# A change to a kernel

A Trainium2 kernel in raw Bass. Each change is traced through the code before it is run; then its result is given, and at the end why.

## The inputs

From the reference program:

~~~python
D_MODEL = 1024
BATCH = 1
SEQ = 512
DEPTH = 2
GRID_W = 64
N_MEM = 256
HEAD_DIM = 64
N_BRANCH = 4
BRANCH_WIDTH = D_MODEL // N_BRANCH
IN_WIDTH = 9 * BRANCH_WIDTH
RET_HEADS = BRANCH_WIDTH // HEAD_DIM
RET_CHUNK = 128
ROPE_THETA = 10000.0
POOL_WINDOWS = (2, 4, 8, 16)
POOL_GROUPS = len(POOL_WINDOWS)
POOL_GROUP_DIM = BRANCH_WIDTH // POOL_GROUPS
NA_HEADS = BRANCH_WIDTH // HEAD_DIM
NA_WIN_ROWS = 8
NA_WIN_COLS = 16
NA_QBLOCK_COLS = 16
NA_KBLOCK_COLS = 2 * NA_QBLOCK_COLS
MEM_HEADS = BRANCH_WIDTH // HEAD_DIM
FF_HIDDEN = -(-8 * D_MODEL // (3 * 256)) * 256
NEG_INF = -1e30
EPS = 1e-6
MEM_LEN = 256
NORM_EPS = 1e-6
BLOCK = 128
SWA_HEADS = 8
SWA_KV_HEADS = 2
SWA_WINDOW = 128
MLA_HEADS = 8
MLA_Q_RANK = 384
MLA_KV_RANK = 256
MLA_NOPE_DIM = 64
MLA_ROPE_DIM = 32
MLA_V_DIM = 64
A_Q = SWA_HEADS * HEAD_DIM
A_KV = SWA_KV_HEADS * HEAD_DIM
EVEN_IN = A_Q + 2 * A_KV + MLA_Q_RANK + MLA_KV_RANK + MLA_ROPE_DIM
DIL_HEADS = D_MODEL // HEAD_DIM
X_HEADS = 4
def setup_inputs(seed=0):
    out = dict(first_inputs(seed))
    for name, value in second_inputs(seed + 1).items():
        if name != "x":
            out[name + "_2"] = value
    return out
def setup_inputs(seed=0):
    import zlib
    import numpy as np
    out = dict(_drawn_inputs(seed))
    spreads = {}
    factors = {'norm_mem_g': 8.0,
     'ret_norm_g': 6.57,
     'pool_scale': 4.115,
     'na_q_norm_g': 8.0,
     'na_k_norm_g': 8.0,
     'na_rpb': 8.0,
     'mem_q_norm_g': 8.0,
     'mem_k_norm_g': 8.0,
     'norm_ffn_g': 2.91,
     'l0_mix_norm_2': 8.0,
     'l0_sinks_2': 64.0,
     'l0_q_norm_2': 8.0,
     'l0_kv_norm_2': 8.0,
     'l0_x_norm_2': 8.0,
     'l0_mem_norm_2': 8.0,
     'l0_ffn_norm_2': 8.0,
     'l1_mix_norm_2': 8.0,
     'l1_x_norm_2': 8.0,
     'l1_mem_norm_2': 8.0,
     'l1_ffn_norm_2': 25.116,
     'final_norm_2': 7.848}
    for name, (base, spread) in spreads.items():
        noise = np.random.default_rng([zlib.crc32(name.encode()), seed]).standard_normal(out[name].shape)
        drawn = base * np.exp(spread * noise) if base else spread * noise
        out[name] = __import__('jax').numpy.asarray(drawn.astype(out[name].dtype))
    for name, factor in factors.items():
        out[name] = (out[name] * factor).astype(out[name].dtype)
    return out
~~~

## The kernel

This version passes the check below. Parts that the changes do not touch are left out, as marked.

~~~python
from contextlib import ExitStack, contextmanager
import numpy as np
import concourse.bass as bass
from concourse import mybir
F32 = mybir.dt.float32
F32R = mybir.dt.float32r
I32 = mybir.dt.int32
ACT = mybir.ActivationFunctionType
ALU = mybir.AluOpType
AX_X = mybir.AxisListType.X
P = 128
D = 1024
S = 512
# ... lines 14 to 27 left out
NEG = -1e30
# ... lines 29 to 62 left out
CREDIT = {"pd_done": RD, "sq_used": 2, "acc_part": 2, "qk_full": 2, "e_full": 0, "pv_done": 2}
# ... lines 64 to 70 left out
    def take(self, name):
        i = self.n.get(name, 0)
        self.n[name] = i + 1
        return i
# ... lines 75 to 100 left out
class Signalled:
    def __init__(self, ins, order):
        self.ins, self.order = ins, order
    def then_inc(self, sem, by):
        self.ins.then_inc(sem, by)
        self.order.last, self.order.item = sem, None
        self.order.count(sem)
    def release(self, pa_done, i):
        self.ins.then_inc(pa_done[i % RA], 1)
        self.order.last, self.order.item = pa_done[i % RA], i
class InOrder:
    def __init__(self, eng, counts, nc):
        self.eng, self.counts, self.last, self.item = eng, counts, None, None
# ... lines 114 to 120 left out
    def wait(self):
        if self.last and self.item is not None:
            self.eng.wait_ge(self.last, self.counts.bank(self.item)[1])
# ... lines 124 to 129 left out
    def tensor_tensor(self, *args):
        self.wait()
        return Signalled(self.vector.tensor_tensor(*args), self)
# ... lines 133 to 153 left out
class Phase:
    def __init__(self, kind, pairs, out, params=None, layer=0):
        self.kind, self.pairs, self.out, self.params, self.layer = kind, pairs, out, params or {}, layer
        self.blocks = ((0, 2), (1,), (3,)) if kind in ("dil", "mla") else ((0, 1), (2, 3))
# ... lines 158 to 164 left out
    def q_slot(self, p, j):
        if self.kind == "na":
            return 2 + p % 2
        return 2 * ((p + 1) % 2) + j if self.kind == "mla" else p % 2
    def k_slot(self, p, j):
        if self.kind == "mla":
            return 2 * ((p + 1) % 2) + j
        if self.kind == "na":
            return 2 + p % 2
        return p if self.kind == "mem" else p % 2
    def key_tiles(self, i):
        if self.kind in ("dil", "mla"):
# ... lines 177 to 190 left out
    def values(self, vbuf, p, j, kt):
        if self.kind == "dil":
# ... lines 193 to 202 left out
    def pieces(self):
        return {"dil": ("Cq", "Ck", "Cv", "Tv")}[self.kind]
RET, LAT = Phase("ret", 2, 0), Phase("latents", 1, 0)
CROSS = Phase("cross", 4, 4)
# ... lines 207 to 230 left out
def front(mem, na):
    beside = [
        [(mem, 0, "Dl"), (mem, 1, "Nk"), (na, 0, "Nq"), (na, 0, "Ck"), (na, 0, "Cv"), (na, 0, "Nk")],
        [(na, 0, "Tv"), (na, 1, "Cq"), (RET, 0, "G"), (na, 1, "Ck"), (na, 1, "Nq"), (RET, 0, "D")],
# ... lines 235 to 237 left out
        [(na, 1, "Cv")],
        [(na, 1, "Tv"), (RET, 1, "Cg")],
        [(RET, 0, "Cv"), (RET, 0, "Cp")],
        [(RET, 0, "Tv"), (RET, 1, "Cv"), (RET, 2, "D")],
        [(RET, 1, "Tv"), (RET, 1, "Cp"), (RET, 2, "X"), (RET, 3, "D")],
# ... lines 243 to 266 left out
    after = {2: [(LAT, 1, "Ws")], 5: [(mla, 2, "Ws")], 6: [(mla, 1, "Ws")],
             9: [(mla, 0, "Ws")], 12: [(mla, 1, "Ws")]}
    return one_run((swa, mla), beside, after)
def one_run(phases, beside, after=None):
    tiles = [(ph, p, a) for ph in phases for p in range(ph.pairs) for a in range(len(ph.tiles))]
    for s in range(0, len(tiles) + 4, 2):
# ... lines 273 to 276 left out
        for one in beside[s // 2]:
            yield ("piece", *one)
        for what, behind in (("T", 2), ("O", 4)):
# ... lines 280 to 282 left out
        for one in (after or {}).get(s // 2, ()):
            yield ("piece", *one)
# ... lines 285 to 291 left out
def schedule(ph):
    n = len(ph.tiles)
    total = ph.pairs * n
    for s in range(0, total + 4, 2):
        p, a = divmod(s, n)
        if s < total:
            for what in "SN":
                for one in (a, a + 1):
                    yield what, ph, p, one
            if a == 0 and p:
                yield "piece", ph, p, "Tv"
            if p + 1 < ph.pairs:
                for what in (("Cq",), ("Ck",), ("Cv",))[a // 2]:
                    yield "piece", ph, p + 1, what
        else:
            yield "piece", ph, (s - total) // 2, "Begin"
        for what, behind in (("T", 2), ("O", 4)):
            for one in (s - behind, s - behind + 1):
                if 0 <= one < total:
                    yield (what, ph, *divmod(one, n))
def build(nc, dram):
    ctx = ExitStack()
    with ctx:
# ... lines 315 to 329 left out
        rx = sb("rx", [P, S])
        pair2 = sb("pair2", [P, 2, S])
# ... lines 332 to 336 left out
        qbuf, kbuf = qk[:, 0:4], qk[:, 4:8]
# ... lines 338 to 354 left out
        latent_root = (qbuf[:, 3], vbuf[:, S:2 * S])
        mem_sq = b_all[:, KT + 4:KT + 8].rearrange("p a n -> p (a n)").rearrange("p (k n) -> p k n", n=MEM)
        mem_temps = (kbuf[:, 3, 0:MEM], kbuf[:, 3, MEM:2 * MEM])
# ... lines 358 to 367 left out
        latent_sq = (vbuf[:, 2 * S:3 * S], vbuf[:, 3 * S:4 * S], qbuf[:, 2])
# ... lines 369 to 396 left out
        pa_done = [sem(f"pa_done{b}") for b in range(RA)]
        pd_full, pd_done = sem("pd_full"), sem("pd_done")
        sq_full, sq_used = sem("sq_full"), sem("sq_used")
        qk_full = sem("qk_full")
# ... lines 401 to 426 left out
        sx_full = sem("sx_full")
        acc_part = sem("acc_part")
        acc_used = sem("acc_used")
        late = sem("late")
        ac, dc = sem("ac"), sem("dc")
# ... lines 432 to 524 left out
        def _(pe):
# ... lines 526 to 564 left out
            def linear(bank, src=H, k_n=KT, k_0=0, width=S, slot=None, w_0=0, hold=None, waits=None):
                s = next_chunk() if slot is None else slot
# ... lines 567 to 643 left out
            def stream_norm(final=False):
                n.take("acc_used")
                bank = bank_a()
                split, summed = n.last("split_full"), n.last("acc_part")
                last = n.n["acc_part"] - 1
                squared = n.at("sx_full", last)
                def sum_up():
                    pe.wait_ge(acc_part, summed - 1)
                    mm(bank[:, :], ones, acc, start=True, stop=False)
                    pe.wait_ge(sx_full, squared)
                    mm(bank[:, :], ones, pair2[:, last % 2], start=False, stop=True).then_inc(acc_used, 1)
                if final:
                    sum_up()
                else:
                    n.late_split, n.sum_up = split, sum_up
            n.ready = {}
            n.latents = {}
            def piece(ph, p, what):
                if what in ("Cq", "Ck"):
                    linear(bank_a()).then_inc(cdone, 1)
                    if ph.kind not in ("na", "mem"):
                        n.ready[ph.kind, p] = n.take("qk_full")
# ... lines 666 to 678 left out
                elif what == "Begin":
                    pe.wait_ge(*n.po_release[0])
                    if ph.kind == "dil":
# ... lines 682 to 687 left out
                elif what == "Cv":
# ... lines 689 to 699 left out
                elif what == "Kr":
                    pe.wait_ge(columns_full, 1)
                    linear(bank_a()).then_inc(cdone, 1)
                    n.take("qk_full")
# ... lines 704 to 745 left out
                elif what in ("Nq", "Nk"):
                    n.ready[ph.kind, p] = n.take("qk_full")
# ... lines 748 to 753 left out
                elif what == "Tv":
# ... lines 755 to 765 left out
                elif what == "Cm":
# ... lines 767 to 770 left out
                    for j in range(2):
                        linear(bank_a(), H, 3, 4, slot=s, w_0=3 * j).then_inc(latent_q, 1)
                        n.ready[ph.kind, p] = n.take("qk_full")
# ... lines 774 to 776 left out
            def attend(ph):
                for what in ph.pieces():
                    piece(ph, 0, what)
                run(schedule(ph))
            def run(steps):
                base, asked, two = {}, [], []
                for what, ph, p, a in steps:
                    if what == "piece":
                        piece(ph, p, a)
# ... lines 786 to 788 left out
                    if what == "S":
                        if a == 0:
                            if (ph.kind, p) in n.ready:
                                pe.wait_ge(qk_full, n.at("qk_full", n.ready.pop((ph.kind, p))))
# ... lines 793 to 798 left out
                        keys = band_keys[r] if ph.kind == "swa" else kbuf[r, ph.k_slot(p, j)]
                        one = []
                        for q, i, k0, kn, at in parts:
                            c0 = ROWS * NA_FIRST[i] if ph.kind == "na" else k0 * P
                            one.append((bank[:, at:at + kn * P], qbuf[r, ph.q_slot(p, j), P * i:P * i + P],
# ... lines 804 to 858 left out
            def retention():
                item = {}
                for i in range(2 * ST + 1):
                    if i < 2 * ST:
                        p, kt = divmod(i, ST)
                        if kt == 0:
                            pe.wait_ge(qk_full, n.at("qk_full", n.ready.pop(("ret", p))))
                        for j in range(2):
                            bank = bank_d()
                            item[i, j] = n.n["pd_done"] - 1
                            n.take("pd_full")
                            r = slice(HD * j, HD * j + HD)
                            mm(bank[:, :], kbuf[r, p, P * kt:P * kt + P], qbuf[r, p], start=True, stop=True)\
# ... lines 872 to 874 left out
                    if i >= 1:
# ... lines 876 to 878 left out
                        pe.wait_ge(pd_done, n.at("pd_done", item[i - 1, 1]))
# ... lines 880 to 884 left out
            def beside_ret(what, p):
                if what == "Z":
                    piece(RET, p, "Z")
# ... lines 888 to 916 left out
            def ffn(last=False, memory2_next=False):
                stream_norm()
# ... lines 919 to 943 left out
            def gates():
                for b in range(4):
                    piece(RET, b, "Z")
# ... lines 947 to 951 left out
                for m in range(KT):
# ... lines 953 to 960 left out
                    if m + 2 < KT:
                        for b in range(4):
                            piece(RET, b, "Z")
                for m in range(KT):
                    n.take("split_full")
            def cross_attention(ph):
# ... lines 967 to 972 left out
                for what, k in cross_steps(ph.layer):
# ... lines 974 to 988 left out
                    elif what == "S":
                        for item in (("Cq", p), ("K", p)):
                            if item in ready:
                                wait_read(pe, n, ready.pop(item))
                        bank = bank_d()
                        n.take("pd_full")
                        keys = kbuf[:, p, 0:MEM] if ph.layer else early_keys[:, p]
                        for q in range(2):
                            i = 2 * half + q
                            ins = mm(bank[:, MEM * q:MEM * q + MEM], qbuf[:, p, P * i:P * i + P], keys,
# ... lines 999 to 1035 left out
            for l in range(2):
                stream_norm()
                for m in range(KT):
                    n.take("split_full")
                mem, na = Phase("mem", 2, 6), Phase("na", 2, 4)
                for k, one in enumerate(before_front(mem, na, l)):
# ... lines 1042 to 1046 left out
                    piece(*one)
                assert n.n.get("pd_done", 0) % RD == 0
                run(front(mem, na))
# ... lines 1050 to 1053 left out
            stream_norm()
            linear(bank_a()).then_inc(cdone, 1)
            n.take("qk_full")
            swa, mla = Phase("swa", 4, 0), Phase("mla", 4, 4)
            piece(swa, 0, "Cq")
            piece(swa, 0, "Cv")
            piece(LAT, 3, "L")
            piece(swa, 0, "Tv")
            run(second(swa, mla))
# ... lines 1063 to 1078 left out
            def cross_and_ffn(cross, last=False):
                stream_norm()
# ... lines 1081 to 1084 left out
            stream_norm()
            attend(Phase("dil", 8, 0))
# ... lines 1087 to 1092 left out
            cross_and_ffn(Phase("cross", 4, 4, layer=1), True)
            stream_norm(True)
        @block.scalar
        def _(act):
# ... lines 1097 to 1099 left out
            def chain(ins):
                ins.then_inc(ac, 1)
                act.wait_ge(ac, n.at("ac", n.take("ac")))
# ... lines 1103 to 1113 left out
            def take_a(out, fn=ACT.Copy, by_chunk=True, view=None, **kw):
# ... lines 1115 to 1117 left out
                src = pa[i % RA][:, :] if view is None else view(pa[i % RA])
# ... lines 1119 to 1149 left out
            def stream_norm():
                i = n.take("pa_done")
                act.wait_ge(acc_used, n.at("acc_used", n.take("acc_used")))
                root_and_square(rx[:, :], pair2[:, 1], pa[i % RA][:, :], 1.0 / D)
# ... lines 1154 to 1181 left out
            def head_root(user, width=S):
                n.rooted.append(user)
                if len(n.rooted) > 2 and n.rooted[-3] is not None:
                    act.wait_ge(qk_full, n.at("qk_full", n.rooted[-3]))
# ... lines 1186 to 1204 left out
            def piece(ph, p, what):
                if what in ("Cq", "Ck"):
                    if (ph.kind, p, what) == ("na", 0, "Cq"):
                        n.unsquared = not_here()
                    elif ph.kind in ("na", "mem"):
                        wait_read(act, n, not_here())
                        square(qbuf[:, ph.q_slot(p, 0)] if what == "Cq" else kbuf[:, ph.k_slot(p, 0)])
# ... lines 1212 to 1216 left out
                elif what == "Km":
                    wait_read(act, n, not_here())
                    square(kbuf[:, p, 0:MEM], MEM)
# ... lines 1220 to 1235 left out
                elif what in ("Cv", "Cp"):
# ... lines 1237 to 1239 left out
                elif what in ("Nq", "Nk"):
                    if (ph.kind, p, what) == ("mem", 1, "Nk"):
                        wait_read(act, n, n.unsquared)
                        square(qbuf[:, 2])
# ... lines 1244 to 1253 left out
                elif what == "Tv" and ph.kind == "swa":
                    take_a(band_values, by_chunk=False)
                elif what == "Tv" and ph.kind != "na":
                    take_a(vbuf[:, (p % 2) * 512:(p % 2) * 512 + 512], by_chunk=False)
                elif what == "Tv":
# ... lines 1259 to 1267 left out
                elif what == "Rc":
                    act.wait_ge(qk_full, n.at("qk_full", n.latents["key"]))
                    for k in range(1, 4):
                        load(kbuf[HD:96, k], kbuf[HD:96, 0], kr_full)
# ... lines 1272 to 1291 left out
                elif what == "Cm":
# ... lines 1293 to 1299 left out
                    f(kbuf[0:HD, ph.k_slot(p, 0)], bank[0:HD, :], ACT.Copy).then_inc(kcopy, 1)
                    n.take("kcopy")
                    f(kbuf[0:HD, ph.k_slot(p, 1)], bank[HD:P, :], ACT.Copy).release(pa_done, i)
# ... lines 1303 to 1305 left out
            def attend(ph):
                for what in ph.pieces():
                    piece(ph, 0, what)
                run(schedule(ph))
            def run(steps):
                banks = 0
                for what, ph, p, a in steps:
                    tiles = len(ph.tiles)
                    if what == "piece":
                        if a == "Tv" and ph.kind == "dil" and p >= 2:
                            act.wait_ge(pv_done, n.at("pv_done", n.first_pv + tiles * (p - 1) - 1))
                        if a == "Cm" and p >= 2:
                            act.wait_ge(m_full, n.at("m_full", n.first_m + tiles * (p - 1) - 1))
                        piece(ph, p, a)
                        continue
                    j, blocks = ph.tiles[a]
                    if what == "S":
                        if (p, a) == (0, 0):
                            n.first_pv, n.first_m = n.n.get("pv_done", 0), n.n.get("e_full", 0)
                        g = n.take("e_full")
                        act.wait_ge(m_full, n.at("m_full", g))
                        bare = ph.kind == "mem"
                        src = pd[banks % RD] if bare else pr[:, g % 5]
                        banks += 1
                        for q, i, k0, kn, at in ph.parts(blocks):
                            c = 2 * (g % 4) + q
                            ins = f(pr[:, g % 5, at:at + kn * P], src[:, at:at + kn * P], ACT.Exp, bias=nm[:, c:c + 1],
                                    scale=1.0 if bare else -1.0, accum_out=ls[:, c:c + 1])
                            if ph.kind == "swa":
                                ins = f(es[:, c:c + 1], col("b0_sink", p + 4 * j), ACT.Exp, bias=nm[:, c:c + 1])
                        ins.then_inc(e_full, 1)
                    elif what == "T":
                        g = n.take("tile_t")
                        act.wait_ge(pv_done, n.free("pv_done", g + n.pv_off, 2))
                        wide = ph.width(blocks)
                        take_a(pt[:, (g + n.pv_off) % 2, 0:wide], by_chunk=False, view=lambda b: b[:, 0:wide])
                    elif what == "O":
                        o = n.take("pv_done")
                        if a == tiles - 1:
                            act.wait_ge(pv_done, n.at("pv_done", o))
                            if ph.kind == "na":
                                hi(by_column_group(b_hi[:, ph.out + p]),
                                   po[p % 2][:, :].rearrange("p (g r c) -> p g r c", r=ROWS, c=GC))
                            else:
                                hi(b_hi[:, ph.out + p], po[p % 2][:, :])
# ... lines 1351 to 1365 left out
            def beside_ret(what, p):
                if what in ("Z", "X"):
                    piece(RET, p, what)
# ... lines 1369 to 1393 left out
            def ffn(next_name=None, between=None):
                stream_norm()
# ... lines 1396 to 1414 left out
            def gates(l):
                for b in range(4):
                    piece(RET, b, "Z")
# ... lines 1418 to 1427 left out
                for m in range(KT):
                    n.take("cdone")
                    if m + 2 < KT:
                        for b in range(4):
                            piece(RET, b, "Z")
# ... lines 1433 to 1442 left out
            def cross_attention(ph, name):
                if ph.layer:
                    memory_norm(name)
                stream_norm()
# ... lines 1447 to 1485 left out
            for l in range(2):
                memory_norm(f"a{l}_mem", range(0 if l else 3, KT))
                stream_norm()
# ... lines 1489 to 1494 left out
                mem, na = Phase("mem", 2, 6), Phase("na", 2, 4)
                for k, one in enumerate(before_front(mem, na, l)):
                    if l == 0 and k == 3:
                        exact_root(rm_a, full_a(False), MEM, kept=mem_temps[0])
                    piece(*one)
# ... lines 1500 to 1502 left out
                run(front(mem, na))
# ... lines 1504 to 1535 left out
            stream_norm()
# ... lines 1537 to 1541 left out
            swa, mla = Phase("swa", 4, 0), Phase("mla", 4, 4)
            piece(swa, 0, "Cq")
            piece(swa, 0, "Cv")
            piece(LAT, 3, "L")
            piece(swa, 0, "Tv")
            run(second(swa, mla))
# ... lines 1548 to 1553 left out
            def cross_and_ffn(l):
                cross_attention(Phase("cross", 4, 4, layer=l), f"b{l}_mem")
                half_residual(f"b{l}_ffn")
                ffn(None if l else "b1_mix")
            load(tabs[:], dram["tabs"][:, 0:512], aux_in[5])
            cross_and_ffn(0)
            stream_norm()
            attend(Phase("dil", 8, 0))
            load_mem("mem2")
            residual(True, "b1_x")
            cross_and_ffn(1)
            stream_norm()
            for k in range(KT):
                act.wait_ge(t_full, n.at("t_full", n.take("t_full")))
                act.dma_start(dram["out"][k], mrg[:, k]).then_inc(out_in, 16)
            act.wait_ge(out_in, 16 * KT)
        @block.vector
        def _(dve):
            n = Counts()
            v = InOrder(dve, n, nc)
            def chain(ins):
                ins.then_inc(dc, 1)
                dve.wait_ge(dc, n.at("dc", n.take("dc")))
            def full_d(by_chunk):
                i = n.take("pd_done")
                if by_chunk:
                    dve.wait_ge(cdone, n.last("cdone"))
                else:
                    dve.wait_ge(pd_full, n.at("pd_full", n.take("pd_full")))
                return i
            def to_t(make, width=S):
                g = n.take("t_full")
                make(t[:, g % 2, 0:width]).then_inc(t_full, 1)
                return g
            def lo(dst, src, hi_tile):
                g = n.take("split_full")
                dve.wait_ge(hi_full, n.at("hi_full", g))
                v.tensor_tensor(dst, src, hi_tile.bitcast(F32), ALU.subtract).then_inc(split_full, 1)
            def lo_t(k, g, dst=None, width=S):
                d_lo, d_hi = dst or (b_lo, b_hi)
                lo(d_lo[:, k], t[:, g % 2, 0:width], d_hi[:, k])
            def wait_root():
                dve.wait_ge(rs_full, n.at("rs_full", n.take("rs_full")))
            def scaled(out, src, gain, r):
                return v.scalar_tensor_tensor(out, src, gain, r, ALU.mult, ALU.mult)
            def exact_root(r, width=S, kept=mean, step=correction, end=None):
                wait_root()
                a, c = kept[:, 0:width], step[:, 0:width]
                chain(v.scalar_tensor_tensor(c, r, -0.5, a, ALU.mult, ALU.mult))
                chain(v.tensor_tensor(c, c, r, ALU.mult))
                ins = v.scalar_tensor_tensor(r, c, 1.5, r, ALU.add, ALU.mult)
                if end:
                    ins.then_inc(end, 1)
                else:
                    chain(ins)
            def memory_norm(name):
                dve.wait_ge(aux_in[6], 16 * (n.take("mem_in") + 1))
                for k in range(KT):
                    g = n.take("split_full")
                    dve.wait_ge(hi_full, n.at("hi_full", g))
                    v.scalar_tensor_tensor(mn_lo[:, k], mraw[:, k], col(name, k), mn_hi[:, k].bitcast(F32), ALU.mult,
                                           ALU.subtract).then_inc(split_full, 1)
            def of_memory(dst, rm):
                n.take("cdone")
# ... lines 1618 to 1625 stand in the diff
                    .release(pa_done, i)
                chain(v.scalar_tensor_tensor(rx[:, :], pair2[:, 0], 1.5, rx[:, :], ALU.add, ALU.mult))
            def clear_sum():
                chain(v.memset(po[0][:, :], D * EPS / P))
            def remainder(m, name):
                g = n.take("split_full")
                dve.wait_ge(hi_full, n.at("hi_full", g))
                v.scalar_tensor_tensor(h_lo[:, m], x[:, m], col(name, m), h_hi[:, m].bitcast(F32), ALU.mult,
                                       ALU.subtract).then_inc(split_full, 1)
            def prepare(m, name=None, split=True):
                if split:
                    remainder(m, name)
                i = n.take("acc_part")
                if m == KT - 1:
                    return v.give(acc_part)
                dve.wait_ge(sx_full, n.at("sx_full", i))
                if m == KT - 2 and n.n.get("acc_used"):
                    dve.wait_ge(acc_used, n.last("acc_used"))
                v.tensor_tensor(acc if m == KT - 2 else po[0][:, :], po[0][:, :], pair2[:, i % 2], ALU.add)\
                    .then_inc(acc_part, 1)
            def late_a(dst):
                dve.wait_ge(cdone, n.last("cdone"))
                i = n.take("pa_done")
                n.take("late")
                v.tensor_tensor(dst, pa[i % RA][:, :], rx[:, :], ALU.mult).then_inc(late, 1)
            def rooted(dst, grouped=False, scale=None):
                n.take("cdone")
                dve.wait_ge(cdone, n.last("cdone"))
                i = n.take("pa_done")
                src, root = pa[i % RA][:, :], rx[:, :]
                if grouped:
                    src, root = by_column_group(src), by_column_group(root)
                    dst = dst.rearrange("p (g r c) -> p g r c", r=ROWS, c=GC)
                if scale is None:
                    ins = v.tensor_tensor(dst, src, root, ALU.mult)
                else:
                    ins = v.scalar_tensor_tensor(dst, src, scale, root, ALU.mult, ALU.mult)
                ins.release(pa_done, i)
            def roped(out, scale=1.0, with_root=True, parts=pair2, turns=rope):
                n.take("qk_full")
                n.take("cdone")
                dve.wait_ge(cdone, n.last("cdone"))
                i = n.take("pa_done")
                chain(v.scalar_tensor_tensor(parts[:, 0], pa[i % RA][:, :], scale, turns[:, 0], ALU.mult, ALU.mult))
                for at in range(0, P, 32):
                    rows, other = slice(at, at + 32), slice(at ^ 32, (at ^ 32) + 32)
                    ins = v.scalar_tensor_tensor(parts[rows, 1], pa[i % RA][other, :], scale, turns[rows, 1], ALU.mult,
                                                 ALU.mult)
                ins.release(pa_done, i)
                if not with_root:
                    return v.tensor_tensor(out, parts[:, 0], parts[:, 1], ALU.add)
                chain(v.tensor_tensor(parts[:, 0], parts[:, 0], parts[:, 1], ALU.add))
                return v.tensor_tensor(out, parts[:, 0], rx[:, :], ALU.mult)
            def roped_columns(out, rows, scale=1.0):
                n.take("qk_full")
                i = n.take("pa_done")
                last = slice(HD, 96)
                chain(v.scalar_tensor_tensor(out[rows], pa[i % RA][rows, :], scale, rope[rows, 2], ALU.mult, ALU.mult))
                v.scalar_tensor_tensor(pair2[last, 1], pa[i % RA][96:P, :], scale, rope[96:P, 3], ALU.mult, ALU.mult)\
                    .release(pa_done, i)
                return v.tensor_tensor(out[last], out[last], pair2[last, 1], ALU.add)
            n.latent = None
# ... lines 1688 to 1690 left out
            def head_normed(out, gain, width=S):
                n.take("qk_full")
# ... lines 1693 to 1696 left out
                v.scalar_tensor_tensor(out, rope[:, 3, 0:width], 1.5, out, ALU.subtract, ALU.mult).then_inc(qk_full, 1)
# ... lines 1698 to 1700 left out
            def piece(ph, p, what):
                if what in ("Cq", "Ck"):
                    if ph.kind in ("na", "mem"):
                        rooted(qbuf[:, ph.q_slot(p, 0)] if what == "Cq" else kbuf[:, ph.k_slot(p, 0)],
                               ph.kind == "na")
                    else:
                        out = qbuf[:, ph.q_slot(p, 0)] if what == "Cq" else kbuf[:, ph.k_slot(p, 0)]
                        roped(out, 0.125 if what == "Cq" and ph.kind in ("dil", "swa") else 1.0, ph.kind == "ret",
                              t if ph.kind == "ret" else pair2, rooted_turns if ph.kind == "swa" else rope)\
                            .then_inc(qk_full, 1)
                elif what == "Ws":
                    pass
                elif what == "Cv":
                    rooted(turned, ph.kind == "na")
                elif what == "Km":
                    of_memory(kbuf[:, p, 0:MEM], rm_a)
# ... lines 1717 to 1737 left out
                    rooted(flat(p, 0, S))
                    n.pool_item.append(n.n["pa_done"] - 1)
                elif what == "Tv":
                    note_a(2 if ph.kind == "na" else 1)
                elif what == "Nq":
                    head_normed(qbuf[:, ph.q_slot(p, 0)], ph.params["q"])
                elif what == "Nk":
                    wide = MEM if ph.kind == "mem" else S
                    head_normed(kbuf[:, ph.k_slot(p, 0), 0:wide], ph.params["k"], wide)
                elif what in ("Md", "Rc"):
                    pass
                elif what == "Mk":
                    chain(v.tensor_copy(rm_x, rm_early))
                elif what == "Kx":
                    of_memory(early_keys[:, p], rm_early)
                elif what == "L":
                    rooted(crope[:, p])
                elif what == "Kr":
                    n.take("cdone")
                    dve.wait_ge(cdone, n.last("cdone"))
                    rows = slice(HD, 96)
                    chain(roped_columns(kbuf[:, 0], rows))
                    v.tensor_tensor(kbuf[rows, 0], kbuf[rows, 0], rx[rows, :], ALU.mult).then_inc(qk_full, 1)
                elif what in ("Qs", "Vs"):
                    pass
                elif what in ("Q", "V"):
                    note_a()
                elif what in ("NQ", "NV"):
                    if what == "NV" or p == 0:
                        wait_root()
                    if what == "NQ":
                        tiles, r, up, out = range(p, min(p + 1, 3)), latent_root[0], 4, (h_lo, h_hi)
                        before = n.latent
                    else:
                        tiles, r, up, out = range(3, 5), latent_root[1], 3, (b_lo, b_hi)
                        before = None
                    for k in tiles:
                        gain = col("b0_qn", k) if k < 3 else col("b0_kvn", k - 3)
                        one = k + up, to_t(lambda o: scaled(o, crope[:, k], gain, r)), out
                        if before:
                            lo_t(*before)
                        before = one
                    if what == "NV" or not tiles:
                        lo_t(*before)
                    else:
                        n.latent = before
                elif what == "U":
                    if p:
                        n.take("cdone")
                    note_a(2)
                elif what == "A":
                    i = n.take("pa_done")
                    if p % 2:
                        n.take("cdone")
                        dve.wait_ge(cdone, n.last("cdone"))
                    else:
                        dve.wait_ge(half_full, p // 2 + 1)
                    v.tensor_tensor(x[:, p], x[:, p], pa[i % RA][:, :], ALU.add).release(pa_done, i)
                elif what == "Cg":
                    rooted(silu[:, p])
                elif what == "Cm":
                    n.take("cdone")
                    for j in range(2):
# ... lines 1801 to 1810 stand in the diff
                    if what == "piece":
                        piece(ph, p, a)
                        continue
                    j, blocks = ph.tiles[a]
                    if what == "S":
                        g = gs[ph.kind, p, a] = n.take("m_full")
                        d = full_d(False)
                        bank, c = pd[d % RD], 2 * (g % 4)
                        if ph.kind == "mem":
                            v.tensor_reduce(nm[:, c:c + 2], bank[:, :].rearrange("p (q k) -> p q k", q=2), AX_X, ALU.max,
                                            negate=True).then_inc(m_full, 1)
                            continue
                        if ph.kind == "na" and (p, a) == (0, 0):
                            dve.wait_ge(aux_in[0], 16 * (ph.layer + 1))
                        for q, i, k0, kn, at in ph.parts(blocks):
                            w = kn * P
                            if ph.kind in ("dil", "mla"):
                                bias = tabs[:, S - w:S]
                            elif ph.kind == "swa":
                                bias = band[:, 256 - w:256]
                            else:
                                bias = nabias[:, 2 * p + j, 256 * i:256 * i + 256]
                            least = nsink[:, p + 4 * j:p + 4 * j + 1] if ph.kind == "swa" else 3.0e38
                            ins = v.tensor_tensor_reduce(pr[:, g % 5, at:at + w], bank[:, at:at + w], bias, -1.0, least,
                                                         ALU.add, ALU.min, nm[:, c + q:c + q + 1])
                        ins.then_inc(pd_done, 1)
                        dve.wait_ge(pd_done, n.at("pd_done", d))
                        v.give(m_full)
                    elif what == "N":
                        g = gs[ph.kind, p, a]
                        cols = slice(2 * (g % 4), 2 * (g % 4) + len(blocks))
                        dve.wait_ge(e_full, n.at("e_full", g))
                        if ph.kind == "mem":
                            v.give(pd_done)
                        if ph.kind == "swa":
                            chain(v.tensor_tensor(ls[:, cols], ls[:, cols], es[:, cols], ALU.add))
                        chain(v.reciprocal(rl[:, cols], ls[:, cols]))
                        for q, i, k0, kn, at in ph.parts(blocks):
                            c, part = cols.start + q, pr[:, g % 5, at:at + kn * P]
                            ins = v.tensor_scalar(part, part, rl[:, c:c + 1], None, ALU.mult)
                        ins.then_inc(n_full, 1)
                    elif what == "T":
                        note_a()
                    elif what == "O":
                        o = n.take("pv_done")
                        if a == len(ph.tiles) - 1:
                            mine, high, low = po[p % 2][:, :], b_hi[:, ph.out + p], b_lo[:, ph.out + p]
                            if ph.kind == "na":
                                mine = mine.rearrange("p (g r c) -> p g r c", r=ROWS, c=GC)
                                high, low = by_column_group(high), by_column_group(low)
                            lo(low, mine, high)
            def decay_table(k):
                p, j = divmod(k, 2)
                if k == 0:
                    dve.wait_ge(aux_in[2], 16 * (n.take("distances") + 1))
                out = dtab[k][:, 0:DELTA]
                part = out if k < 3 else kbuf[:, 2:4].rearrange("p a n -> p (a n)")[:, 0:DELTA]
                chain(v.tensor_scalar(part, distance, lg[:, 3, 2 * p + j:2 * p + j + 1], None, ALU.mult))
                v.scalar_tensor_tensor(out, distance, lg[:, 4, 4 + 2 * p + j:5 + 2 * p + j], part,
                                       ALU.mult, ALU.min).then_inc(dt_part, 1)
            def retention(l):
                first = n.n["pv_done"]
# ... lines 1873 to 1915 left out
            def pool_steps(l):
# ... lines 1917 to 1920 left out
                acc = [kbuf[:, 2:4].rearrange("p a n -> p (a n)"), qbuf[:, 2:4].rearrange("p a n -> p (a n)")]
# ... lines 1922 to 1978 left out
            def ffn(next_name, between=None, beside=None):
                stream_norm()
                for number, g in enumerate(GROUPS):
                    def up(j):
# ... lines 1983 to 1991 left out
                        v.tensor_tensor(t[:, tt % 2], t[:, tt % 2], rx[:, :], ALU.mult).then_inc(t_full, 1)
# ... lines 1993 to 2040 left out
            def cross_attention(ph, name):
                if ph.layer:
                    memory_norm(name)
                stream_norm()
                gs = {}
                for what, k in cross_steps(ph.layer):
                    p, half = divmod(k, 2)
                    if what == "Cq":
                        rooted(qbuf[:, k], scale=float(P) ** -0.5)
                    elif what == "K":
                        of_memory(kbuf[:, k, 0:MEM], rm_x)
# ... lines 2052 to 2083 left out
            dve.sem_inc(qk_full, 2)
# ... lines 2085 to 2124 left out
                    yield chain(v.tensor_tensor(mem2_flat[:, 0:wide], mem2_flat[:, 0:wide], mem2_flat[:, wide:2 * wide],
                                                ALU.add))
                yield v.tensor_tensor(mem2_flat[:, 0:MEM], mem2_flat[:, 0:MEM], mem2_flat[:, MEM:2 * MEM], ALU.add)\
                    .then_inc(mem2_sum, 1)
            clear_sum()
            for k in range(KT):
                dve.wait_ge(x_in[k], 16)
                remainder(k, "a0_mix")
            for k in range(KT):
                if k == KT - 1:
                    v.wait()
                prepare(k, split=False)
            for l in range(2):
                memory_norm(f"a{l}_mem")
                stream_norm()
                if l == 0:
                    dve.wait_ge(rope_in, 16)
                if l:
                    dve.wait_ge(root_back, 16)
                mem = Phase("mem", 2, 6, {"q": sgain[:, 2 * l + 1:2 * l + 2], "k": col(f"a{l}_mk")})
                na = Phase("na", 2, 4, {"q": sgain[:, 2 * l:2 * l + 1], "k": col(f"a{l}_nak")}, l)
                n.pool, n.pool_item = pool_steps(l), []
                for k, one in enumerate(before_front(mem, na, l)):
                    if l == 0 and k == 3:
                        note_a()
                        exact_root(rm_a, MEM, kept=mem_temps[0], step=mem_temps[1], end=rm_full)
                    piece(*one)
                run(front(mem, na))
                retention(l)
                gates(l)
                residual(f"a{l}_ffn")
                def memory2_root(number):
                    if number == 2:
                        note_a()
                        exact_root(rm_early, MEM, kept=early_temps[0], step=early_temps[1])
                if l == 0:
                    ffn("a1_mix")
                else:
                    ffn("b0_mix", memory2_root, beside=lambda number: angles(number) if number < 2 else memory2_sum())
            stream_norm()
            dve.wait_ge(trig_full, 5)
            dve.wait_ge(mem2_kept, 32)
            chain(v.tensor_scalar(nsink[:, :], par[:, COLS["b0_sink"]:COLS["b0_sink"] + 8], -1.0, None, ALU.mult))
            swa, mla = Phase("swa", 4, 0), Phase("mla", 4, 4)
            for k in range(2):
                chain(v.tensor_tensor(rooted_turns[:, k], rope[:, k], rx[:, :], ALU.mult))
            roped(band_keys, 1.0, False, turns=rooted_turns).then_inc(qk_full, 1)
            piece(swa, 0, "Cq")
            piece(swa, 0, "Cv")
            piece(LAT, 3, "L")
            piece(swa, 0, "Tv")
            dve.wait_ge(aux_in[7], 16)
            dve.wait_ge(aux_in[5], 16)
            run(second(swa, mla))
            def half_residual(name):
                clear_sum()
                for m in range(8):
                    add_x(m, m % 2 == 1)
                    prepare(m, name)
            half_residual("b0_x")
            def cross_and_ffn(l):
                cross_attention(Phase("cross", 4, 4, layer=l), f"b{l}_mem")
# ... lines 2187 to 2197 stand in the diff
            for k in range(KT):
                n.take("t_full")
                scaled(mrg[:, k], x[:, k], col("final", k), rx[:, :]).then_inc(t_full, 1)
def _tiles(w):
    k, m = w.shape
    return w.reshape(k // P, P, m).transpose(1, 0, 2)
def _chunks(w):
    t = _tiles(w)
    return [t[:, :, P * m:P * m + P].reshape(P, 1024) for m in range(w.shape[1] // P)]
def _ffn(w_in, w_out):
    up = _chunks(w_in)
    down = _tiles(w_out)
    out, at = [], 0
    for g in GROUPS:
        for j in range(at, at + g):
            out += [up[j], up[FT + j]]
        for m in range(KT):
            c = np.zeros((P, 8, P), np.float32)
            c[:, 0:g] = down[:, at:at + g, P * m:P * m + P]
            out.append(c.reshape(P, 1024))
        at += g
    return out
def _stream(a):
    zero = np.zeros((P, 1024), np.float32)
    out = []
    for l in range(2):
        rq, rk, rv, rg, pv, nq, nk, nv, mq = (_chunks(w) for w in np.split(a["w_in"][l], 9, axis=1))
        mk, mv = (_chunks(w) for w in np.split(a["w_mem_kv"][l], 2, axis=1))
        out += [*mq, *mv, *mk, nv[0], nq[0], nk[0], nq[1], nk[1], nv[1]]
        for p in range(2):
            out += [rq[p], rk[p], rv[p], rg[p]]
        out += [*pv, zero, zero]
        gate = _chunks(a["w_gate"][l])
        up = a["w_branch"][l].reshape(4, 2, P, D).transpose(2, 0, 1, 3).reshape(P, 8, D)
        for m in range(KT):
            out += [gate[KT * b + m] for b in range(4)]
            out.append(up[:, :, P * m:P * m + P].reshape(P, 1024))
        out += _chunks(a["w_out"][l])
        out += _ffn(a["w_ffn_in"][l], a["w_ffn_out"][l])
    def cross(l):
        k, v = np.split(a[f"l{l}_w_xkv_2"], 2, axis=1)
        o = [*_chunks(a[f"l{l}_w_xq_2"]), *_chunks(v), *_chunks(k)]
        xo = _tiles(a[f"l{l}_w_xo_2"])
        for c in range(4):
            o.append(np.concatenate([xo[:, :, P * m:P * m + P] for m in (2 * c, 2 * c + 1)], axis=1).reshape(P, 1024))
        return o + _ffn(np.concatenate([a[f"l{l}_w_gate_2"], a[f"l{l}_w_up_2"]], axis=1), a[f"l{l}_w_down_2"])
    w = a["l0_w_in_2"]
    order = [h for p in range(4) for h in (p, p + 4)]
    wq = w[:, 0:512].reshape(D, 8, HD)[:, order].reshape(D, 512)
    out += [*_chunks(w[:, 512:640]), *_chunks(w[:, 640:768]), *_chunks(wq), *_chunks(w[:, 768:1408])]
    kr = np.zeros((D, P), np.float32)
    kr[:, HD:96] = w[:, 1408:1440]
    out += _chunks(kr)
    ukv = a["l0_w_ukv_2"].reshape(256, 8, 2, HD)
    out.append(_tiles(ukv[:, :, 1].reshape(256, 512)).reshape(P, 1024))
    uq = _tiles(a["l0_w_uq_2"]).reshape(P, 3, 8, 96)
    kn = _tiles(ukv[:, :, 0].reshape(256, 512))
    for p in range(4):
        c = np.zeros((P, 8, P), np.float32)
        for j in range(2):
            c[:, 3 * j:3 * j + 3, 0:96] = uq[:, :, 2 * p + j]
        c[:, 6:8] = kn[:, :, P * p:P * p + P]
# ... lines 2260 to 2299 left out
def _tables():
# ... lines 2301 to 2304 left out
    dil = np.where(count > 0, np.log(np.maximum(count, 1)), NEG)
# ... lines 2306 to 2308 left out
    tabs = np.concatenate([dil, causal, window], axis=1).astype(np.float32)
# ... lines 2310 to 2341 left out
def kernel(**inputs):
    import concourse.bacc as bacc
    from concourse.bass_utils import run_bass_kernel_spmd as run
# ... lines 2345 to 2360 left out
    r = run(nc, [{f"in_{k}": v for k, v in arrays.items()}], core_ids=[0])
    y = r.results[0]["out_y"]
    return y.reshape(D, S).T.reshape(1, S, D)
~~~

## The check

Each version is built for the chip and then run in the instruction-level simulator with its race detector on. The run must end, and the outputs must be finite and agree with the reference within bounds. A version can fail by a data race, a semaphore race, a deadlock, NaN or inf, wrong values, a read of memory that it has not written, or a refusal by the build. The simulator fills memory that was never written with NaN and refuses most reads of bytes that still belong to an earlier tile.

## Change 1, to the kernel above

~~~diff
--- before.py
+++ after.py
@@ -1618,8 +1618,8 @@
                 dve.wait_ge(cdone, n.last("cdone"))
                 i = n.take("pa_done")
                 v.tensor_tensor(dst, pa[i % RA][:, 0:MEM], rm, ALU.mult).release(pa_done, i)
-            def stream_norm():
-                i = n.take("pa_done")
+            def stream_norm(i=None):
+                i = n.take("pa_done") if i is None else i
                 n.take("acc_used")
                 wait_root()
                 v.scalar_tensor_tensor(pair2[:, 0], pa[i % RA][:, :], -0.5 / D, pair2[:, 1], ALU.mult, ALU.mult)\
@@ -1801,10 +1801,6 @@
                         dve.wait_ge(latent_q, 2 * p + j + 1)
                         roped_columns(qbuf[:, ph.q_slot(p, j)], slice(0, 96), 96.0 ** -0.5).then_inc(qk_full, 1)
                     note_a()
-            def attend(ph):
-                for what in ph.pieces():
-                    piece(ph, 0, what)
-                run(schedule(ph))
             def run(steps):
                 gs = {}
                 for what, ph, p, a in steps:
@@ -2187,11 +2183,20 @@
                 half_residual(f"b{l}_ffn")
                 ffn("final" if l else "b1_mix")
             cross_and_ffn(0)
-            stream_norm()
+            dil = Phase("dil", 8, 0)
+            item = n.take("pa_done")
+            first_q, first_k = qbuf[:, dil.q_slot(0, 0)], kbuf[:, dil.k_slot(0, 0)]
+            chain(roped(first_q, 0.125, False))
+            stream_norm(item)
+            v.tensor_tensor(first_q, first_q, rx[:, :], ALU.mult).then_inc(qk_full, 1)
+            chain(roped(first_k, 1.0, False))
+            v.tensor_tensor(first_k, first_k, rx[:, :], ALU.mult).then_inc(qk_full, 1)
+            piece(dil, 0, "Cv")
+            piece(dil, 0, "Tv")
             for k in range(2):
                 chain(v.tensor_tensor(rope[:, k], rope[:, k], rx[:, :], ALU.mult))
             dve.wait_ge(aux_in[5], 32)
-            attend(Phase("dil", 8, 0))
+            run(schedule(dil))
             residual("b1_x")
             cross_and_ffn(1)
             stream_norm()
~~~

### Trace

1. The diff, hunk by hunk, all on the Vector queue.
 - Hunk 1: `stream_norm(i=None)` accepts an item already taken. It touches the `pa_done` count, `pa[i % RA]`, `pair2[:, 0]`, `pair2[:, 1]`, `rx`.
 - Hunk 2: the Vector `attend` goes away, with no wait of its own inside it.
 - Hunk 3: before the dilated phase, `item` is taken, then `roped(first_q, 0.125, False)` runs, then `stream_norm(item)`, then a multiply of `first_q` by `rx`. After that the key is roped and multiplied, `Cv` and `Tv` follow, and the turns are scaled by `rx`. `run(schedule(dil))` replaces `attend`. Buffers: `qbuf[:, 0]`, `kbuf[:, 0]`, `turned`, `pair2`, `rope`, `rx`, `pa`. Semaphores: `qk_full`, `cdone`, `pa_done`, `dc`, with a wait on `rs_full` through `wait_root`.

2. Item numbering in the `pa` ring. The PE side of `stream_norm` begins with a bank from `bank_a()`, and the projection `Cq` takes the next one through `linear(bank_a())`. Call the norm's item N. Vector: `item` = N, then `roped` takes N+1, the second `roped` takes N+2, and `Cv` takes N+3. The PE and Scalar sides count N, then Cq, Ck, Cv. The numbers agree. The release of N+1 comes before that of N, but `release` increments `pa_done[i % RA]`, one semaphore per bank, so adjacent items do not share a count unless RA is 1. The ring depth stands in omitted lines.

3. Can the queues hang? Vector's first wait is `dve.wait_ge(cdone, n.last("cdone"))` for Cq. The PE defers the sum through `n.late_split, n.sum_up = split, sum_up`, and the body of `linear` that calls it is left out. The sum needs `acc_part` and `sx_full`, both raised from work issued before this point (`prepare` for m = 7 does `v.give(acc_part)`, and the Scalar squares precede its own `stream_norm`). Nothing printed makes Cq's linear depend on the early `roped` or on the root. Vector then waits for the root, which Scalar produces after `acc_used`. No cycle is visible.

4. Signals. `roped` takes `qk_full` once each, and each final multiply does `.then_inc(qk_full, 1)`, so two takes meet two increments. `chain(roped(...))` increments `dc` and waits, so the write of `first_q` is complete before the later multiply reads it. The PE reads `qbuf` only after `qk_full` for that pair, which is now raised by the multiply. That edge holds.

5. The arithmetic. Formerly rope was scaled by `rx` and then applied. Now the turned value is multiplied by `rx`. `rx` varies over the free dimension only, as the norm is a sum over partitions through `ones`, so the exchange with the partition rotation is valid. The rope scaling for later pairs follows both first-pair uses. In intent the values match.

6. Scratch memory of `roped`. Its default is `parts=pair2`, and both new calls leave it so. The first call writes:
 - `parts[:, 0]`, that is `pair2[:, 0]`, all 512 columns;
 - `parts[rows, 1]` for at = 0, 32, 64, 96, that is `pair2[0:32, 1]`, `pair2[32:64, 1]`, `pair2[64:96, 1]`, `pair2[96:128, 1]`: the whole of `pair2[:, 1]`.
 Question: does anyone else own `pair2[:, 1]` at that moment?

7. The owners on other engines. The PE's `sum_up` reads `pair2[:, last % 2]`. With eight takes of `acc_part` per norm, `last` is 8k+7, odd, so it reads `pair2[:, 1]`. Then Scalar does `act.wait_ge(acc_used, ...)` and `root_and_square(rx[:, :], pair2[:, 1], pa[i % RA][:, :], 1.0 / D)`, handing over `pair2[:, 1]` as the place of the square. Vector's `stream_norm` then reads `pair2[:, 1]` as an operand: `v.scalar_tensor_tensor(pair2[:, 0], pa[i % RA][:, :], -0.5 / D, pair2[:, 1], ...)`. So the square of the root must sit there from Scalar's write until that read.

8. Is Vector's early write ordered against Scalar's write? Vector has waited on `cdone` only. `cdone` is incremented by the PE's `linear` and says nothing of Scalar's root and square. The wait on Scalar is `wait_root()`, and it stands inside `stream_norm(item)`, after the `roped`. In the other direction, Scalar waits on `acc_used`, incremented by the PE's last `sum_up` matmul, which does not depend on the `roped`. Neither direction has an edge: two engines write the same 512 columns of `pair2[:, 1]` unordered. The Trainium skill's architecture page says the engines run in parallel and meet only through semaphores.

9. Does the omitted place of `sum_up` rescue it? If it runs inside Cq's linear before the matmul that raises `cdone`, the PE's read is finished when Vector writes, but Scalar's root is computed just while Vector ropes. If it runs after that matmul, the PE's own read of `pair2[:, 1]` also races with Vector. Both placements leave a conflict. Scalar could only be held by a wait, its own or through another engine, on something Vector raises after the `roped`. The Scalar code is unchanged and served the earlier order, in which `wait_root` came before any `roped`. A wait of that kind would have hung it.

10. Consequences in values. If Scalar writes first, Vector's turned halves overwrite the square. The correction `-0.5 / D * pa * pair2[:, 1]` then uses query data, and `rx` becomes wrong for every column. If Vector writes first, its add `v.tensor_tensor(out, parts[:, 0], parts[:, 1], ALU.add)` may read the square in place of the second half. Only a favourable timing between the add and Scalar's write gives correct numbers. The contention remains whichever happens.

11. Remaining places. The second `roped` (key) runs after `stream_norm` has chained its last operation, so `pair2` is free there, as for `band_keys` in the printed swa code. `first_q` and `first_k` overwrite slots last read by PE matmuls that precede Cq on the queue, and the `cdone` wait covers them. Operands are SBUF plus one PSUM input, legal for Vector. `run(schedule(dil))` equals the removed `attend` body after its four pieces.

12. Weighing. The fault found is the unordered use of `pair2[:, 1]` by Vector's early `roped` against Scalar's root-square write and possibly the PE's read. It exists on every schedule, because no semaphore path links the accesses, and the race detector should meet it before the outputs are compared. Wrong values are the likely second effect. The forecast is a data race.

Verdict before the run: it fails with a data race (chance of passing: 3 in 100).

### Result

The version failed with a data race.

~~~text
RaceCondition: Single-core race (core 0)
WRITE(pair2) without proper synchronization with prior op READ(pair2) which is PE instruction #9994, but this WRITE is only synchronized with PE instructions through #9992.
Prior Instruction I-10891 :  PE Matmult wait:S[sx_full]>=64 out=[dt.float32@pa0_set:[[512, 128], [1, 512]]] in=[dt.float32@pair2_set+512:[[1024, 128], [1, 512]], dt.float32@mats_set+256:[[384, 128], [1, 128]]] start_tensor_calc=False stop_tensor_calc=True tile_size=(128, 128) tile_position=(0, 0)  update:S[acc_used]++1
Current Instruction I-23360 : DVE TensorScalarPtr wait:S[dc]>=299 out=[dt.float32@pair2_set+512:[[1024, 32], [1, 512]]] in=[dt.float32@pa1_set+16384:[[512, 32], [1, 512]], 0.125, dt.float32@rope_set+512:[[2048, 32], [1, 512]]] op0=AluOpType.mult reverse0=False op1=AluOpType.mult reverse1=False apply_transpose=False is_tensor_scalar_addr=False is_scalar_tensor_tensor=True is_tensor_tensor_scan=False negate_second_output=False 
~~~

## Why change 1 failed

Another version passed the same check. Against the failing version:

~~~diff
--- before.py
+++ after.py
@@ -2186,7 +2186,7 @@
             dil = Phase("dil", 8, 0)
             item = n.take("pa_done")
             first_q, first_k = qbuf[:, dil.q_slot(0, 0)], kbuf[:, dil.k_slot(0, 0)]
-            chain(roped(first_q, 0.125, False))
+            chain(roped(first_q, 0.125, False, t))
             stream_norm(item)
             v.tensor_tensor(first_q, first_q, rx[:, :], ALU.mult).then_inc(qk_full, 1)
             chain(roped(first_k, 1.0, False))
~~~

The early `chain(roped(first_q, 0.125, False))` keeps the default `parts=pair2`, so its turning loop writes `pair2[rows, 1]`. Before that, Vector waits only with `dve.wait_ge(cdone, n.last("cdone"))`.

The PE defers the norm's last matmul through `n.sum_up`. That matmul is `mm(bank[:, :], ones, pair2[:, last % 2], ...)`. The message's `sx_full` >= 64 gives `last` = 63, hence `pair2[:, 1]`, printed as `pair2_set+512`. The matmul, I-10891, is PE instruction #9994, while the `cdone` edge reaches only #9992 (likely the end of the Cq projection). I-23360 writes the first 32 rows of the same columns, so nothing orders it after the read.

In the passing kernel, `stream_norm()` came first. Its `wait_root()` followed Scalar's root, which itself waits on `acc_used` from this matmul, and that protected the same `roped` lines.

The repair passes `t` as `parts`. It moves both scratch halves out of `pair2`, which cures the race with the PE's read and also leaves Scalar's square in `pair2[:, 1]` alone. Earlier readers of `t` stand in left-out lines; there the run only shows a pass.

The deciding edges come from the code and the message. The Trainium skill's architecture page calls unsynchronised concurrent access a real hazard, so a chip could sum query data into the mean or lose the square (not run).

The trace in hindsight. The forecast was right. Steps 6 to 9 decided it: `pair2[:, 1]` written behind `cdone` alone. Step 9 left the place of `sum_up` open because `linear` is left out; the message settles it, #9994 against #9992, so the read comes after the covered matmul.

Step 10 is false in "Only a favourable timing between the add and Scalar's write gives correct numbers": the PE's read must also have finished before Vector's write, or the sum of squares itself is wrong. Step 12 ranked Scalar's write first and the PE's read as "possibly"; the checker named the PE's read. The Scalar conflict was a second real one by the printed waits (not run), and the passing version lacks it. Step 2's open RA doubt closes too: the message prints `pa0_set` and `pa1_set`.

To carry over. When a helper is moved ahead of a wait, list its default scratch buffers and check that each one's earlier readers and writers on other engines are ordered by a wait still in front of the helper, deferred matmuls included, and that the next writer on another engine is held until something signalled after the helper.
